# A change to a kernel

A Trainium2 kernel in Tile. Each change is traced through the code before it is run; then its result is given, and at the end why.

## The inputs

From the reference program:

~~~python
D_MODEL = 2048
BATCH = 1
SEQ = 256
DEPTH = 2
DEC_BATCH = 8
DEC_SEQ = 1
PAST_LEN = 2048
PAGE_SIZE = 128
N_EVEN = (DEPTH + 1) // 2
N_ODD = DEPTH // 2
MIX_HALF = D_MODEL // 2
RET_HEADS = 4
RET_DK = MIX_HALF // RET_HEADS
RET_CHUNK = 128
HG_HEADS = 8
HG_DK = MIX_HALF // HG_HEADS
HG_DV = MIX_HALF // HG_HEADS
HG_CHUNK = 64
S5_GROUP = 16
S5_GROUPS = D_MODEL // S5_GROUP
S5_STATE = 64
D_FF = -(-8 * D_MODEL // (3 * 256)) * 256
ROPE_BASE = 10000.0
EPS = 1e-6
kernel_name = "retention_hgrn2_s5_hybrid_step"
~~~

The reference program's inputs, by name, type and shape:

~~~text
x_prompt: float32 [1, 256, 2048]
x_sample: float32 [8, 1, 2048]
state_ret: float32 [1, 8, 4, 256, 256]
state_hgrn: float32 [1, 8, 8, 128, 128]
state_s5_re: float32 [1, 8, 128, 64]
state_s5_im: float32 [1, 8, 128, 64]
attn_norm_g: float32 [1, 2048]
w_in: float32 [1, 2048, 8192]
ret_gn_g: float32 [1, 1024]
hg_lb: float32 [3, 1024]
hg_gn_g: float32 [1, 1024]
w_out: float32 [1, 2048, 2048]
ssm_norm_g: float32 [1, 2048]
s5_lam_re: float32 [1, 128, 64]
s5_lam_im: float32 [1, 128, 64]
s5_log_dt: float32 [1, 128]
s5_b_re: float32 [1, 128, 64, 16]
s5_b_im: float32 [1, 128, 64, 16]
s5_c_re: float32 [1, 128, 16, 64]
s5_c_im: float32 [1, 128, 16, 64]
s5_d: float32 [1, 2048]
w_glu_a: float32 [1, 2048, 2048]
w_glu_b: float32 [1, 2048, 2048]
ffn_norm_g: float32 [2, 2048]
w_ffn_gate: float32 [2, 2048, 5632]
w_ffn_up: float32 [2, 2048, 5632]
w_ffn_down: float32 [2, 5632, 2048]
final_norm_g: float32 [2048]
~~~

## The kernel

This version passes the check below. Parts that the changes do not touch are left out, as marked.

~~~python
from contextlib import ExitStack
import numpy as np
import concourse.bacc as bacc
import concourse.bass as bass
import concourse.tile as tile
from concourse import mybir
from concourse.bass_utils import run_bass_kernel_spmd
F32 = mybir.dt.float32
F32R = mybir.dt.float32r
AF = mybir.ActivationFunctionType
OP = mybir.AluOpType
D = 2048
KT = 16
NP = 256
NS = 8
T = NP + NS
DFF = 5632
FT = DFF // 128
RH = 4
HH = 8
EPS = 1e-6
CHUNKS = ((0, 16), (16, 32), (32, 44))
KPERM = [0, 1, 2, 3, 4, 5, 8, 9, 10, 11, 12, 13, 14, 15, 6, 7]
C_MASK, C_KDEC, C_W = 0, 7 * 64, 7 * 64 + 8
P_G0, P_GF0, P_G1, P_GF1, P_GFIN, P_RGN, P_HGN, P_LB, P_W = 0, 16, 32, 48, 64, 80, 88, 96, 120
class Block:
    def __init__(self, evac, tag="acc", bufs=2):
        self.evac, self.tag, self.bufs = evac, tag, bufs
        self.done = self.total = 0
        self.acc = None
class Unit:
    def __init__(self, blk, ap, rhs):
        self.blk, self.ap, self.rhs = blk, ap, rhs
        self.nk = len(rhs)
        blk.total += self.nk
class Step:
    def __init__(self, ctx, tc):
        self.tc, self.nc = tc, tc.nc
        pool = lambda name, **kw: ctx.enter_context(tc.tile_pool(name=name, bufs=1, **kw))
# ... lines 40 to 44 left out
        self.mx = None
        self.units, self.order, self.active = [], [], []
        self.nd = self.nsp = 0
        self.extra = 0
        self.relief = 0
        self.every = 0
        self.acts = None
        self.hold = None
    def plan(self, segs):
        for u, a, b in segs:
            if a == 0:
                u.idx = len(self.units)
                self.units.append(u)
            self.order.append((u, a, b))
    def plan_blocks(self, blocks):
        for us in blocks:
            self.plan([(u, 0, u.nk) for u in us])
    def load(self, i):
        u = self.units[i]
        u.raw = self.wp.tile([128, 8, 128], F32, name="raw", bufs=4)[:, :u.nk]
        self.nc.sync.dma_start(u.raw, u.ap)
    def split(self, i):
        u = self.units[i]
        u.hi = self.wp.tile([128, 8, 128], F32R, name="whi", bufs=4)[:, :u.nk]
        u.lo = self.wp.tile([128, 8, 128], F32R, name="wlo", bufs=4)[:, :u.nk]
        self.nc.scalar.activation(u.hi, u.raw, AF.Copy)
        e = self.nc.vector
        if self.relief > 0:
            self.relief -= 1
            e = self.nc.gpsimd
        elif self.every and i % self.every == 0:
            e = self.nc.gpsimd
        e.tensor_sub(u.lo, u.raw, u.hi.bitcast(F32))
    def ahead(self, i):
        low = min([i] + [e[0].idx for e in self.order[:4] if not callable(e)])
        n = min(len(self.units), low + 4)
        m = min(len(self.units), low + 8)
        while self.nsp < min(i + 4, n) or self.nd < min(i + 8, m):
            if self.nd < min(self.nsp + 4, m):
                self.load(self.nd)
                self.nd += 1
            else:
                self.split(self.nsp)
                self.nsp += 1
    def stream(self):
        mm = self.nc.tensor.matmul
        while self.order:
            u = self.order.pop(0)
            if callable(u):
                u()
                continue
            u, a, b = u
            self.ahead(u.idx)
            k = u.blk
            if k.acc is None:
                k.acc = self.ps.tile([128, 512], F32, name=k.tag, bufs=k.bufs)[:, :T]
            for j in range(a, b):
                while u.rhs[j]() is None:
                    self.extra += 1
                    self.slot()
# ... lines 105 to 109 left out
            if k.done == k.total:
                if self.hold is None:
                    k.evac(k.acc)
                else:
                    self.hold.append((k.evac, k.acc))
            self.slot()
    def slot(self):
        for g in list(self.active):
            if next(g, "end") == "end":
                self.active.remove(g)
    def drain(self):
        while self.active:
            self.slot()
    def phase(self):
        if self.mx is not None:
            self.mxs.close()
        self.mxs = ExitStack()
        self.mx = self.mxs.enter_context(self.tc.tile_pool(name=f"mx{len(self.units)}", bufs=1))
    def pt(self, tag="t", bufs=2):
        return self.ps.tile([128, 512], F32, name="p" + tag, bufs=bufs)
    def st(self, tag, bufs=1, w=T, dt=F32):
        return self.mx.tile([128, w], dt, name=tag, bufs=bufs)
    def act_set(self, name):
        if self.acts != name:
            self.nc.scalar.preload_act_table_set(name)
        self.acts = name
    def act(self, out, in_, func, **kw):
        if func in (AF.Ln, AF.Exp):
            self.act_set("natural_log_exp_and_others")
        else:
            self.acts = None
        self.nc.scalar.activation(out, in_, func, **kw)
    def rstd(self, out, sq, scale=1.0, w=T, tag=""):
        V = self.nc.vector
        t = self.st("lnt" + tag, 1)[:, :w]
        self.act(t, sq, AF.Ln, scale=scale, bias=self.eps)
        self.act(out, t, AF.Exp, scale=-0.5)
        yield
        V.scalar_tensor_tensor(t, out, -0.5 * scale, out, op0=OP.mult, op1=OP.mult)
        V.scalar_tensor_tensor(t, sq, EPS / scale, t, op0=OP.add, op1=OP.mult)
        yield
        V.scalar_tensor_tensor(out, t, 1.5, out, op0=OP.add, op1=OP.mult)
    def setup(self):
        per, nc = self.per, self.nc
        self.par = per.tile([128, P_W], F32, name="par")
        self.ident = per.tile([128, 128], F32, name="ident")
        self.xh = per.tile([128, KT, T], F32R, name="xh")
        self.xl = per.tile([128, KT, T], F32R, name="xl")
        self.a2h = per.tile([128, KT, T], F32R, name="a2h")
        self.a2l = per.tile([128, KT, T], F32R, name="a2l")
        self.R = per.tile([128, T], F32, name="R")
        self.onesD = per.tile([128, 128], F32, name="onesD")
        nc.vector.memset(self.onesD, 1.0 / D)
        self.eps = per.tile([128, 1], F32, name="eps")
        nc.vector.memset(self.eps, EPS)
        self.xmov = [(lambda kt=kt: (self.xh[:, kt], self.xl[:, kt])) for kt in range(KT)]
    def big(self):
        return self.per.tile([128, KT, T], F32, name="x")
    def operand(self, kt, g):
        gk = self.par[:, g + kt:g + kt + 1]
        self.nc.scalar.activation(self.xh[:, kt], self.x[:, kt], AF.Copy, scale=gk)
        self.nc.vector.scalar_tensor_tensor(self.xl[:, kt], self.x[:, kt], gk, self.xh[:, kt].bitcast(F32),
                                            op0=OP.mult, op1=OP.subtract)
    def square(self, kt, ss):
        if kt == 0:
            self.nc.scalar.activation(ss, self.x[:, kt], AF.Square)
        else:
            sq = self.st("sq", 2)
            self.nc.scalar.activation(sq, self.x[:, kt], AF.Square)
            self.nc.vector.tensor_add(ss, ss, sq)
    def token_rstd(self, ss):
        p = self.pt()
        self.nc.tensor.matmul(p[:, :T], self.onesD, ss, start=True, stop=True)
        yield from self.rstd(self.R, p[:, :T])
    def norm(self, ss):
        self.hold = []
        def run():
            yield from self.token_rstd(ss)
            held, self.hold = self.hold, None
            for f, acc in held:
                f(acc)
        self.active.append(run())
def layer0(S, I, O):
    nc, per, mx = S.nc, S.per, S.mx
    V, A, G, PE = nc.vector, nc.scalar, nc.gpsimd, nc.tensor
    big, operand, square, token_rstd, xmov = S.big, S.operand, S.square, S.token_rstd, S.xmov
    xh, xl, a2h, a2l, R, par, ident = S.xh, S.xl, S.a2h, S.a2l, S.R, S.par, S.ident
    S.x = x = big()
    cst = mx.tile([128, C_W], F32, name="cst")
    ones = {D: S.onesD}
    for n in (1, 256):
        ones[n] = mx.tile([128, 128], F32, name=f"ones{n}")
        V.memset(ones[n], 1.0 / n)
    warm = mx.tile([128, 1], F32, name="warm")
    V.memset(warm, 0.0)
    ready = set()
    amov = [(lambda kt=kt: (a2h[:, kt], a2l[:, kt]) if kt in ready else None) for kt in KPERM]
    cosR = mx.tile([128, T], F32, name="cosR")
    sinR = mx.tile([128, T], F32, name="sinR")
    lb = mx.tile([128, HH], F32, name="lb")
    lb1 = mx.tile([128, HH], F32, name="lb1")
    qz = mx.tile([128, 2, NS, 32], F32, name="qz")
    G.memset(qz, 0.0)
    def finish(kt, a, sg):
        V.tensor_mul(a, a, sg)
        A.activation(a2h[:, kt], a, AF.Copy)
        yield
        V.tensor_sub(a2l[:, kt], a, a2h[:, kt].bitcast(F32))
        ready.add(kt)
    def bcast_rows(v, n, name):
        d = S.dr.tile([128 * n, NS], F32, name=name + "d", bufs=2)
        for i in range(n):
            G.dma_start(d[128 * i:128 * i + 128], v[i][:, NP:T])
        vb = mx.tile([128, 2048], F32, name="vb", bufs=1)[:, :128 * n * NS].rearrange("p (v s) -> p v s", s=NS)
        G.dma_start(vb, bass.AP(tensor=d.tensor, offset=d.offset, ap=[[0, 128], [NS, 128 * n], [1, NS]]))
        return vb
    def qz_fill(t, q):
        for h in range(2):
            V.tensor_copy(qz[:, t, 4 * h:4 * h + 4, h:h + 1],
                          q[:, NP + 4 * h:NP + 4 * h + 4].rearrange("p (s o) -> p s o", o=1))
# ... lines 230 to 243 left out
    def ret_sample(h, H):
        st = {}
        def fetch(t, c):
            st[t, c] = mx.tile([128, 4, 256], F32, name="st", bufs=4)
            G.dma_start(st[t, c], I["sret"][h, t, :, 4 * c:4 * c + 4])
        fetch(0, 0)
        fetch(0, 1)
        while "v1" not in H:
            yield
        vb = bcast_rows([H["v0"], H["v1"]], 2, "vr")
        for _ in range(3):
            yield
        while "kr1" not in H:
            yield
        def update(t, c):
            k, stc = H[f"kr{t}"], st[t, c]
            if c == 0:
                V.tensor_scalar(k[:, NP:], k[:, NP:], 1.0 / 16, None, op0=OP.mult)
            A.activation(stc, stc, AF.Copy, scale=gammas[h])
            for g in range(4):
                s = 4 * c + g
                V.scalar_tensor_tensor(stc[:, g], vb[:, :, s], k[:, NP + s:NP + s + 1], stc[:, g],
                                       op0=OP.mult, op1=OP.add)
        def read(t, c):
            for g in range(4):
                PE.matmul(p[32 * g:32 * g + 32, :256], qz[:, t, 4 * c + g], st[t, c][:, g], start=t == 0 and c == 0,
                          stop=t == 1 and c == 1, tile_position=(0, 32 * g))
            G.dma_start(O["o_sret"][h, t, :, 4 * c:4 * c + 4], st[t, c])
        fetch(1, 0)
        fetch(1, 1)
        for i in range(4):
            update(i // 2, i % 2)
            yield
        while "qr1" not in H:
            yield
        for t in range(2):
# ... lines 280 to 359 left out
    def hg_sample(h, H):
        st = mx.tile([128, NS, 128], F32, name="st", bufs=4)
# ... lines 362 to 365 left out
        for _ in range(3):
# ... lines 367 to 385 left out
    score = [mx.tile([128, 2, 128], F32, name=f"score{i}") for i in range(2)]
# ... lines 387 to 390 left out
    def hg_head(h, H):
# ... lines 392 to 398 left out
        P = {0: f[:, :NP]}
        def decay(l):
            Pv = P[l - 1].rearrange("p (b t) -> p b t", t=2)
            bc = lambda t: Pv[:, :, t:t + 1].to_broadcast([128, NP >> l, 1 << (l - 1)])
            kv, qv = halves(k, l - 1), halves(q, l - 1)
            V.tensor_mul(kv[:, :, 0, :], kv[:, :, 0, :], bc(1))
            V.tensor_mul(qv[:, :, 1, :], qv[:, :, 1, :], bc(0))
            off = NP - (NP >> (l - 1))
            P[l] = pw[:, off:off + (NP >> l)]
            V.tensor_mul(P[l], Pv[:, :, 0], Pv[:, :, 1])
# ... lines 409 to 476 left out
    def in_block(b, evac):
        blk = Block(evac)
        return [Unit(blk, I["w_in"][b, :, 8 * i:8 * i + 8, :], xmov[8 * i:8 * i + 8]) for i in range(2)]
    def rot_first(H, n):
        def f(acc):
            H[n + "c"], H[n + "s"] = H["big"][:, 0], H["big"][:, 1]
            V.tensor_mul(H[n + "c"], acc, cosR)
            V.tensor_mul(H[n + "s"], acc, sinR)
        return f
    def rot_second(H, n):
        def f(acc):
            u1, u2 = H["big"][:, 2], H["big"][:, 3]
            V.tensor_mul(u1, acc, sinR)
            V.tensor_mul(u2, acc, cosR)
            i = 4 if n == "q" else 6
            r0, r1 = H["big"][:, i], H["big"][:, i + 1]
            V.tensor_sub(r0, H[n + "c"], u1)
            V.tensor_add(r1, H[n + "s"], u2)
            H[n + "r0"], H[n + "r1"] = r0, r1
        return f
    def place(H, tag):
        if tag == 8:
            H["big"] = big()
        return H["big"][:, tag] if isinstance(tag, int) else S.st(tag, 2)
    def plain(H, n, tag):
        def f(acc):
            H[n] = place(H, tag)
            V.tensor_mul(H[n], acc, R)
        return f
    def silu(H, n, tag):
        def f(acc):
            t = S.st("pre", 1)
            V.tensor_mul(t, acc, R)
            H[n] = place(H, tag)
            S.act(H[n], t, AF.Silu)
        return f
    def forget(H, h):
        def f(acc):
            t = S.st("pre", 1)
            V.tensor_mul(t, acc, R)
            S.act(t, t, AF.Sigmoid)
            H["f"], H["k"] = S.st("hf", 2), S.st("hk", 2)
            V.tensor_scalar(H["f"], t, lb1[:, h:h + 1], lb[:, h:h + 1], op0=OP.mult, op1=OP.add)
            V.tensor_scalar(H["k"], H["f"], -1.0, 1.0, op0=OP.mult, op1=OP.add)
        return f
    heads, samples = [], []
    def ret_blocks(h):
        H = {}
        heads.append((ret_head, h, H))
        samples.append(ret_sample(h, H))
        return [in_block(16 + 2 * h, plain(H, "v0", 8)), in_block(17 + 2 * h, plain(H, "v1", 9)),
                in_block(8 + 2 * h, rot_first(H, "k")), in_block(9 + 2 * h, rot_second(H, "k")),
                in_block(2 * h, rot_first(H, "q")), in_block(2 * h + 1, rot_second(H, "q")),
                in_block(24 + 2 * h, silu(H, "g0", 10)), in_block(25 + 2 * h, silu(H, "g1", 11))]
    def hg_blocks(h):
        H = {}
        heads.append((hg_head, h, H))
        samples.append(hg_sample(h, H))
        return [in_block(48 + h, plain(H, "v", "hv")), in_block(40 + h, forget(H, h)),
                in_block(32 + h, silu(H, "q", "hq")), in_block(56 + h, silu(H, "g", "hg"))]
# ... lines 537 to 542 left out
    S.plan([(b[0], 0, 8) for b in blocks[:4]] + [(b[1], 0, 8) for b in blocks[:4]])
    S.plan_blocks(blocks[4:])
    SY = nc.sync
    u0 = S.units[0]
    u0.raw = S.wp.tile([128, 8, 128], F32, name="raw", bufs=4)
    u0.hi = S.wp.tile([128, 8, 128], F32R, name="whi", bufs=4)
    u0.lo = S.wp.tile([128, 8, 128], F32R, name="wlo", bufs=4)
# ... lines 550 to 563 left out
    S.nd = 4
    A.activation(warm, warm, AF.Copy)
    for kt in range(0, 8, 2):
# ... lines 567 to 570 left out
    vb = mx.tile([128, 2048], F32, name="vb", bufs=1)
    sp = [vb[:, 2 * T * i:2 * T * i + 2 * T] for i in range(3)]
    def squares(n):
        t = sp[n and 1 + n % 2]
        A.activation(t, x[:, 2 * n:2 * n + 2].rearrange("p a n -> p (a n)"), AF.Square)
        if n:
            G.tensor_add(sp[0], sp[0], t)
# ... lines 578 to 583 left out
    S.nsp = 4
# ... lines 585 to 588 left out
    S.hold = []
# ... lines 590 to 605 left out
        held, S.hold = S.hold, None
        for f, acc in held:
            f(acc)
    def lower_bounds():
        e = mx.tile([128, 4, HH], F32, name="lbe")
# ... lines 611 to 613 left out
        for r in range(3):
            V.tensor_sub(e[:, r], lbv[:, r], e[:, 3])
        S.act(e[:, :3], e[:, :3], AF.Exp)
        V.tensor_add(e[:, 3], e[:, 0], e[:, 1])
        V.tensor_add(e[:, 3], e[:, 3], e[:, 2])
        V.reciprocal(e[:, 3], e[:, 3])
        V.tensor_mul(lb, e[:, 0], e[:, 3])
        V.tensor_scalar(lb1, lb, -1.0, 1.0, op0=OP.mult, op1=OP.add)
    S.active.append(first_norm())
    xin = {}
    def fetch_x(nt):
        if nt < KT:
            xin[nt] = S.st("hv", 2)
            G.dma_start(xin[nt], I["xT"][:, nt])
    state = {"samp": True}
    def mixers():
# ... lines 630 to 632 left out
        for _ in range(4):
            yield
        while todo or mains or tails or samp or samples:
            if samp is None and samples:
                samp = samples.pop(0)
            if samp is not None and next(samp, "end") == "end":
                samp = None
            state["samp"] = samp is not None or samples
            for key in list(tails):
                if next(tails[key], "end") == "end":
                    del tails[key]
            if mains:
# ... lines 645 to 650 left out
                else:
                    mains.append((key, g))
            if not mains and todo:
                fn, h, H = todo[0]
                if ("qr1" if fn is ret_head else "q") in H:
# ... lines 656 to 658 left out
                    next(mains[0][1])
                    mains.append(mains.pop(0))
                    if not todo:
                        fetch_x(0)
                        fetch_x(1)
            yield
    S.every = 8
    S.active.append(mixers())
    def out_first(nt, g, ss):
        def f(acc):
            if nt == 0:
                S.x = big()
            V.tensor_add(S.x[:, nt], xin.pop(nt), acc)
            fetch_x(nt + 2)
            if nt == KT - 1:
                operand(nt, g)
                square(nt, ss)
            else:
                S.active.append(next_operand(nt, g, ss))
        return f
    def next_operand(nt, g, ss):
        yield
        operand(nt, g)
        square(nt, ss)
    ss1 = per.tile([128, T], F32, name="ssx", bufs=2)
# ... lines 684 to 688 left out
    def sampled():
        while state["samp"]:
            S.slot()
    for i, b in enumerate(ob[:6]):
        if i == 5:
            S.order.append(sampled)
        S.plan([(b[0], 0, 8)])
        if i in (0, 1, 2, 3):
            S.order.append(S.slot)
    S.plan([(b[1], i, j) for i, j in ((0, 4), (4, 6), (6, 8)) for b in ob[:4]])
    S.plan([(b[1], 0, 8) for b in ob[4:6]])
# ... lines 700 to 703 left out
MAGIC = 12582912.0
def cmul(V, o, a, b, t):
    V.tensor_mul(t[0], a[0], b[0])
    V.tensor_mul(t[1], a[1], b[1])
    yield
    V.tensor_sub(o[0], t[0], t[1])
    V.tensor_mul(t[0], a[0], b[1])
    yield
    V.tensor_mul(t[1], a[1], b[0])
    V.tensor_add(o[1], t[0], t[1])
    yield
def s5_tables(S, I):
    nc = S.nc
    V, A, G, PE = nc.vector, nc.scalar, nc.gpsimd, nc.tensor
    outer, inner = ExitStack(), ExitStack()
    mo = outer.enter_context(S.tc.tile_pool(name="s5o", bufs=1))
    mp = [inner.enter_context(S.tc.tile_pool(name="s5i", bufs=1))]
    new = lambda name, shape, bufs=1, dt=F32: mp[0].tile(shape, dt, name=name, bufs=bufs)
    keep = lambda name, shape: mo.tile(shape, F32, name=name)
    col = lambda name: new(name, [128, 64])
    prm = new("prm", [128, 3, 64])
    G.dma_start(prm, I["s5p"])
    dg, dcol = keep("dg", [128, 2, KT]), keep("dcol", [128, KT])
    G.dma_start(dg, I["s5dk"])
    G.tensor_mul(dcol, dg[:, 0], dg[:, 1])
    mask16 = keep("mask16", [128, 16])
    G.dma_start(mask16, I["mask16"])
    lr, li, ld = prm[:, 0], prm[:, 1], prm[:, 2]
    S.every = 3
    ts, tt, stt = V.tensor_scalar, V.tensor_tensor, V.scalar_tensor_tensor
    yield
    def vexp(x, e, em1):
        xc, k, r, p, s2 = (col(f"e{i}") for i in range(5))
        ts(xc, x, -87.0, 88.0, op0=OP.max, op1=OP.min)
        ts(k, xc, 1.4426950408889634, None, op0=OP.mult)
        ts(k, k, MAGIC, None, op0=OP.add)
        ts(k, k, -MAGIC, None, op0=OP.add)
        stt(r, k, -LN2H, xc, op0=OP.mult, op1=OP.add)
        stt(r, k, -LN2L, r, op0=OP.mult, op1=OP.add)
        yield
        ts(p, r, 1.0 / 40320, None, op0=OP.mult)
        for i in (5040, 720, 120, 24, 6, 2, 1):
            stt(p, p, 1.0 / i, r, op0=OP.add, op1=OP.mult)
            if i == 120:
                yield
        yield
        ts(k, k, 127.0, 8388608.0, op0=OP.add, op1=OP.mult)
        ki = new("ki", [128, 64], 1, mybir.dt.int32)
        V.tensor_copy(ki, k)
        s2 = ki.bitcast(F32)
        V.tensor_mul(p, p, s2)
        if e is not None:
            V.tensor_add(e, p, s2)
        if em1 is not None:
            ts(k, s2, -1.0, None, op0=OP.add)
            V.tensor_add(em1, p, k)
        yield
# ... lines 761 to 784 left out
    def double(s, cm):
        stt(p, cm, 1.0, s, op0=OP.add, op1=OP.mult)
        stt(cm, s, -2.0, s, op0=OP.mult, op1=OP.mult)
        ts(s, p, 2.0, None, op0=OP.mult)
# ... lines 789 to 793 left out
    G.memset(pw[:, 1, :, 0:1], 0.0)
    one = lambda v: v.rearrange("p (n o) -> p n o", o=1)
    ar, ai, am1 = col("ar"), col("ai"), col("am1")
    V.tensor_mul(am1, E, cm)
# ... lines 798 to 826 left out
    for _ in range(3):
# ... lines 828 to 845 left out
    mp[0] = inner.enter_context(S.tc.tile_pool(name="s5k", bufs=1))
    def rotations():
# ... lines 848 to 851 left out
        n = 1
        while n < 32:
            ts(cc, cm, 1.0, None, op0=OP.add)
            V.tensor_mul(p, cc, cc)
# ... lines 856 to 867 left out
            else:
                w = min(n, 8)
                for off in range(0, n, w):
                    t = [new(f"rt{i}", [128, 64, 8])[:, :, :w] for i in range(2)]
                    bc = lambda v: one(v).to_broadcast([128, 64, w])
                    yield from cmul(V, [rot[:, i, :, n + off:n + off + w] for i in range(2)],
                                    [rot[:, i, :, off:off + w] for i in range(2)], (bc(cc), bc(s)), t)
# ... lines 875 to 884 left out
    for i in range(2):
        G.memset(bz[i], 0.0)
        G.memset(kp[i], 0.0)
    S.wb, S.wc, S.bn = [], [], []
    exp4 = lambda v, n: v.rearrange("p q (o c) -> p q o c", o=1).to_broadcast([128, 4, n, 16])
    pow4 = lambda v, n: v.rearrange("p q (e o) -> p q e o", o=1).to_broadcast([128, 4, n, 16])
    def coefs(kt):
        bc = new("bc", [128, 5, 4, 16], 2)
        G.dma_start(bc, I["s5t"][kt])
        return bc
    def through(kt, Tt, W):
# ... lines 896 to 898 left out
        for q in range(4):
            for i in range(2):
                PE.matmul(p[32 * q:32 * q + 32, :128], Bz[:, i, q].rearrange("p r c -> p (r c)"),
                          Tt[:, i, q, :8].rearrange("p e c -> p (e c)"), start=i == 0, stop=i == 1,
                          tile_position=(0, 32 * q))
        A.activation(Kp[:, 112:], p[:, :128], AF.Copy)
# ... lines 905 to 908 left out
        d = S.dr.tile([128, 8, 256], F32, name=f"wb{kt}", bufs=1)
        S.wb.append(d)
        w = new("wbt", [128, 1024])
        wv = w.rearrange("p (q r i s) -> p i q r s", q=4, r=2, i=2)
        for i in range(2):
            p = S.pt()
            for q in range(4):
                PE.transpose(p[:, 128 * q:128 * q + 128], W[:, i, q].rearrange("p j c -> p (j c)"), S.ident)
            A.activation(wv[:, i], p.rearrange("p (q r s) -> p q r s", q=4, r=2), AF.Copy)
            yield
        for j in range(8):
            G.dma_start(d[16 * j:16 * j + 16, :, 128:].rearrange("c g x -> g c x"),
                        Kp[:, 16 * (7 - j):16 * (7 - j) + 128])
        G.dma_start(d[:, :, :128], w.rearrange("p (g x) -> p g x", g=8))
        if kt % 4 == 0:
            S.bn.append(S.dr.tile([128, 4, 128], F32, name=f"bn{kt // 4}", bufs=1))
        for q in range(4):
            G.dma_start(S.bn[-1][32 * q:32 * q + 32, kt % 4].rearrange("(c r) x -> c r x", r=2),
                        w[112:, 256 * q:256 * q + 256].rearrange("c (r x) -> c r x", r=2))
    S.every = 4
    pend = []
    def tick(turn=False):
        for g in list(pend):
            if next(g, "end") == "end":
                pend.remove(g)
        if turn:
            next(turns, None)
    for kt in range(KT):
# ... lines 937 to 947 left out
        for _ in cmul(G, [bb[:, i] for i in range(2)], [bc[:, i] for i in range(2)], c2, tm):
# ... lines 949 to 951 left out
        C, P = [exp4(bc[:, 2 + i], 9) for i in range(2)], [pow4(pw[:, i, q4], 9) for i in range(2)]
        Tt = new("T", [128, 2, 4, 9, 16], 2)
        scratch = lambda n: [new(f"t{i}", [128, 4, 9, 16])[:, :, :n] for i in range(2)]
        t = scratch(9)
        V.tensor_mul(t[0], C[0], P[0])
# ... lines 957 to 960 left out
        yield
        V.tensor_add(Tt[:, 0], t[0], t[1])
        tick()
        yield
# ... lines 965 to 970 left out
        yield
        V.tensor_sub(Tt[:, 1], t[0], t[1])
        tick()
        yield
        Bz = bz[kt % 2]
        for h in range(2):
            A.activation(Bz[64 * h:64 * h + 64, :, :, h], bb[64 * h:64 * h + 64], AF.Copy)
        d = S.dr.tile([128, 2, 4, 128], F32, name=f"wc{kt}", bufs=1)
        G.dma_start(d, Tt[:, :, :, 1:9].rearrange("p r q e c -> p r q (e c)"))
        S.wc.append(d)
        tick(True)
        yield
        W = new("W", [128, 2, 4, 8, 16])
        B, P = [exp4(bb[:, i], 8) for i in range(2)], [pow4(fall[:, i, q4], 8) for i in range(2)]
        t = scratch(8)
# ... lines 986 to 997 left out
        yield
        pend.append(through(kt, Tt, W))
    while pend:
        tick(True)
        yield
    S.k0 = S.dr.tile([128, KT, 16], F32, name="k0d", bufs=1)
    G.dma_start(S.k0, k0)
    for _ in turns:
        yield
    inner.close()
    inner = ExitStack()
    mp[0] = inner.enter_context(S.tc.tile_pool(name="s5h", bufs=1))
    cts = {}
    def fetch_ct(kt):
        if kt < KT:
            cts[kt] = new("ct", [128, 4, 128], 2)
            G.dma_start(cts[kt], I["s5c"][:, kt:kt + 4])
    fetch_ct(0)
    pa = S.pt()
    PE.transpose(pa[:64, :128], rar, S.ident)
    PE.transpose(pa[:64, 128:256], rai, S.ident)
    at = new("at", [64, 256])
    A.activation(at, pa[:64, :256], AF.Copy)
    ad = S.dr.tile([2, 4, 2, KT, 64], F32, name="ad", bufs=1)
    for r in range(2):
        for h in range(2):
            G.dma_start(ad[r, :, h].rearrange("q k x -> k q x"), at[:, 128 * r + 64 * h:128 * r + 64 * h + 64])
    yield
    S.ah = S.dr.tile([64, KT, 2, 64], F32, name="ah", bufs=1)
    py = S.pt("o", 1)
    mask2 = new("mask2", [128, 2])
    G.dma_start(mask2, I["mask2"])
    for h in range(2):
        a8 = new("a8", [64, 2, 8, 64])
        for r in range(2):
            G.dma_start(a8[:, r], bass.AP(tensor=ad.tensor, offset=ad.offset + 8192 * r + 512 * h,
                                          ap=[[1024, 8], [0, 8], [1, 512]]))
        h0 = new("h0", [64, 2, 8, 64])
        G.dma_start(h0, I["s5h"][:, :, 8 * h:8 * h + 8])
        for _ in range(3):
            yield
        t = [new(f"rt{i}", [64, 8, 64]) for i in range(2)]
        ah = new("ah", [64, 8, 2, 64])
        yield from cmul(V, [ah[:, :, r] for r in range(2)], [a8[:, r] for r in range(2)],
                        [h0[:, r] for r in range(2)], t)
        G.dma_start(S.ah[:, 8 * h:8 * h + 8], ah)
        yield
        for b in range(2):
            kt = 8 * h + 4 * b
            ct = cts.pop(kt)
            fetch_ct(kt + 4)
            A.activation(ct[64:], ct[64:], AF.Copy, scale=-1.0)
            yield
            pa = S.pt()
            for k in range(4):
                PE.transpose(pa[:, 64 * k:64 * k + 64], ah[:, 4 * b + k].rearrange("p r s -> p (r s)"), S.ident[:64, :64])
            hT = new("hT", [128, 256])
            A.activation(hT, pa[:, :256], AF.Copy)
            yield
            for k in range(4):
                o = 16 * (kt + k)
                for q in range(4):
                    PE.matmul(py[32 * q:32 * q + 32, o:o + 16], ct[:, k, 32 * q:32 * q + 32],
                              hT[:, 64 * k + 16 * q:64 * k + 16 * q + 16], start=True, stop=True,
                              tile_position=(0, 32 * q))
# ... lines 1063 to 1069 left out
    S.tables = True
def s5(S, I, O, ss, zready):
    nc, per, wp = S.nc, S.per, S.wp
    V, A, G, PE, SY = nc.vector, nc.scalar, nc.gpsimd, nc.tensor, nc.sync
    while not S.tables:
        yield
    pool = ExitStack()
    mp = pool.enter_context(S.tc.tile_pool(name="s5m", bufs=1))
    new = lambda name, shape, bufs=1: mp.tile(shape, F32, name=name, bufs=bufs)
    flat = lambda v: v.rearrange("p a b -> p (a b)")
    wcs = [new(f"wcs{i}", [128, 1024]) for i in range(8)]
    WB = {}
    ring = lambda name, dt: wp.tile([128, 8, 128], dt, name=name, bufs=4)
    def load_wb(kt, hs=(0, 1)):
        for h in hs:
# ... lines 1085 to 1094 left out
            else:
                o = {(1, 1): 12, (10, 0): 12, (10, 1): 0, (11, 0): 0, (11, 1): 4, (12, 0): 4, (12, 1): 8, (13, 0): 8, (13, 1): 12}[kt, h]
                t = flat((S.a2h, S.a2l)[h][:, o:o + 4].bitcast(F32))[:, :1024]
            WB[kt, h] = t.rearrange("p (g x) -> p g x", g=4)
            SY.dma_start(WB[kt, h], S.wb[kt][:, 4 * h:4 * h + 4])
    def load_wc(kt):
        if kt < KT:
            SY.dma_start(wcs[kt % 8], S.wc[kt].rearrange("p i q x -> p (i q x)"))
    for _ in range(4):
        yield
    for kt in range(2, 6):
# ... lines 1106 to 1120 left out
    for kt in range(KT):
# ... lines 1122 to 1125 left out
    fin = new("fin", [128, 2, 64])
    while S.X is None:
        yield
    for kt in range(2):
# ... lines 1130 to 1134 left out
    yield
    while S.nd < len(S.units):
        yield
    for kt in range(6, 8):
        load_wb(kt)
    while S.nsp < len(S.units):
        yield
    for kt in range(8, 10):
# ... lines 1143 to 1159 left out
    for _ in S.rstd(rj, ms, w=40):
        pass
    S.act_set("gelu_apprx_tanh_and_others")
    U, X = S.U, S.X
    Hb = [X[:, 1056 * i:1056 * i + 1056].rearrange("p (r a n) -> p r a n", r=2, a=16) for i in range(2)]
    tm = X[:, 3136:4160].rearrange("p (r x) -> p r x", r=2)
    def scale(e, a, b):
        u = U[:, a:b].rearrange("p k r (q n) -> p (k r q) n", q=4)
        e.tensor_mul(u, u, rj[:, :32].rearrange("p (o n) -> p o n", o=1).to_broadcast([128, 8 * (b - a), 32]))
# ... lines 1169 to 1176 left out
    def products(kb, ks=range(4)):
        for k in ks:
            p = S.pt()
            v = p.rearrange("p (b r x) -> p b r x", b=4, r=2)
            for r in range(2):
                for q in range(4):
                    PE.matmul(v[32 * q:32 * q + 32, :, r], U[:, 4 * kb + k, r, 32 * q:32 * q + 32],
                              WB[4 * kb + k, q // 2][:, 2 * (q % 2) + r].rearrange("p (b x) -> p b x", b=4),
                              start=r == 0, stop=True, tile_position=(0, 32 * q), skip_group_check=True)
            if k % 2 == 0:
                sB[kb, k // 2] = flat(ring("wlo", F32R).bitcast(F32))
            A.activation(sB[kb, k // 2][:, 512 * (k % 2):512 * (k % 2) + 512], p, AF.Copy)
    def to_states(kb, ks=range(4)):
        if 0 in ks:
            pT[kb] = [S.pt("a", 2) for _ in range(2)]
        for k in ks:
            for i in range(2):
                o = 512 * (k % 2) + 128 * i
                PE.transpose(pT[kb][i][:, 128 * k:128 * k + 128], sB[kb, k // 2][:, o:o + 128], S.ident)
    def inject(kb):
        pc[kb] = [S.pt("o", 1), S.pt("s", 1)]
        for r in range(2):
            for i in range(2):
                o = pc[kb][r][:, 256 * i:256 * i + 256].rearrange("p (k b x) -> p k b x", k=2, b=2)
                v = sB[kb, i].rearrange("p (k b r x) -> p k b r x", k=2, b=4, r=2)[:, :, 2:, r]
                if kb == 0:
                    PE.matmul(o, S.ident, v, start=i == 0, stop=True, skip_group_check=True)
                else:
                    A.activation(o, v, AF.Copy)
    mags = {}
    def multipliers(kb):
        mags[kb] = new("magx", [128, 16, 32])
        A.activation(mags[kb], S.mag8[:, 16 * kb:16 * kb + 16].rearrange("p (a o) -> p a o", o=1).to_broadcast([128, 16, 32]),
                     AF.Copy)
        G.memset(mags[kb][:, :, 0:1], 0.0)
    H = {}
    def turn(kb, a=0, b=512):
        if a == 0:
            H[kb, "w"] = [S.ps.tile([128, 512], F32, name="acc", bufs=2) if kb < 3 else S.pt() for _ in range(2)]
        c, s = (flat(S.rot[:, i, 16 * kb:16 * kb + 16])[:, a:b] for i in range(2))
        p = [v[:, a:b] for v in pT[kb]]
        w0, w1, t0, t1 = [v[:, a:b] for v in H[kb, "w"]] + [tm[:, i, a:b] for i in range(2)]
        V.tensor_mul(w0, p[0], c)
        V.tensor_mul(t0, p[1], s)
        V.tensor_mul(w1, p[1], c)
        V.tensor_mul(t1, p[0], s)
        V.tensor_add(w0, w0, t0)
        V.tensor_sub(w1, w1, t1)
# ... lines 1225 to 1240 left out
    def outputs(kb):
        for k in range(4):
            W = wcs[(4 * kb + k) % 8].rearrange("p (i q x) -> p i q x", i=2, q=4)
# ... lines 1244 to 1255 left out
    def activate(kb):
        for i in range(2):
            zs[kb, i] = new("zs", [128, 512], 2)
            for r in range(2):
                A.activation(zs[kb, i].rearrange("p (y r) -> p r y", r=2)[:, r], pc[kb][r][:, 256 * i:256 * i + 256],
                             AF.Gelu_apprx_tanh)
    def features(kb):
        for i in range(2):
            zt = new("zt", [128, 512], 2)
            V.transpose(zt, zs[kb, i])
            for k in range(2):
                kt = 4 * kb + 2 * i + k
                v = lambda t: t[:, kt, :NP].rearrange("p (n j) -> p j n", j=8)
                src = zt[:, 256 * k:256 * k + 256].rearrange("p (j n) -> p j n", j=8)
                A.activation(v(S.a2h), src, AF.Copy)
                (G if kb < 3 else V).tensor_sub(v(S.a2l), src, v(S.a2h).bitcast(F32))
    def sample():
        p = S.pt()
        for kt in range(KT):
# ... lines 1275 to 1291 left out
        A.activation(ys, ys, AF.Gelu_apprx_tanh)
        v = lambda t: t[:, :, NP:]
        A.activation(v(S.a2h), ys, AF.Copy)
        yield
        V.tensor_sub(v(S.a2l), ys, v(S.a2h).bitcast(F32))
    smp = sample()
    more = lambda: next(smp, None)
    multipliers(0)
    products(0, (0, 1, 2))
# ... lines 1301 to 1306 left out
    for kt in range(4):
# ... lines 1308 to 1343 left out
    for _ in range(2):
# ... lines 1345 to 1360 left out
def sample_states(S, I, O):
    nc = S.nc
    flat = lambda v: v.rearrange("p a b -> p (a b)")
    pool = ExitStack()
    mp = pool.enter_context(S.tc.tile_pool(name="s5s", bufs=1))
    mask8 = mp.tile([128, 8], F32, name="mask8")
    nc.sync.dma_start(mask8, I["mask8"])
    for kb in range(4):
        ah, bn = mp.tile([64, 4, 128], F32, name="ah"), mp.tile([128, 4, 128], F32, name="bn")
        nc.sync.dma_start(ah, S.ah[:, 4 * kb:4 * kb + 4].rearrange("p k r s -> p k (r s)"))
        nc.sync.dma_start(bn, S.bn[kb])
        um = mp.tile([128, 4, 8, NS], F32, name="um")
        nc.gpsimd.tensor_mul(um, mask8.rearrange("p (a g o) -> p a g o", a=1, o=1).to_broadcast([128, 4, 8, NS]),
                             S.us[:, 4 * kb:4 * kb + 4].rearrange("p k (o s) -> p k o s", o=1).to_broadcast(
                                 [128, 4, 8, NS]))
        for _ in range(4):
            yield
        p = S.pt()
        for k in range(4):
            nc.tensor.matmul(p[:64, 128 * k:128 * k + 128], flat(um[:, k]), bn[:, k], start=True, stop=True)
        nc.vector.tensor_add(flat(ah), flat(ah), p[:64])
        nc.sync.dma_start(O["o_s5s"][:, 4 * kb:4 * kb + 4], ah)
        yield
    pool.close()
def out_block(ap, mov, ev, n=2):
    blk = Block(ev)
    w = len(mov) // n
    return [Unit(blk, ap[:, w * i:w * i + w], mov[w * i:w * i + w]) for i in range(n)]
def ffn(S, I, layer, after):
    V, A = S.nc.vector, S.nc.scalar
    R = S.R
    hmov = [(lambda k=k: (S.a2h[:, k], S.a2l[:, k])) for k in range(KT)]
    def gate(H):
        def f(acc):
            t, H["s"] = S.st("pre", 2), S.st("sg", 2)
            V.tensor_mul(t, acc, R)
            S.act(H["s"], t, AF.Silu)
        return f
    def up(H, k):
        def f(acc):
            t = S.st("up", 2)
            V.tensor_mul(t, acc, R)
            V.tensor_mul(t, t, H["s"])
            A.activation(S.a2h[:, k], t, AF.Copy)
            V.tensor_sub(S.a2l[:, k], t, S.a2h[:, k].bitcast(F32))
        return f
    def down(nt, last):
        def f(acc):
            V.tensor_add(S.x[:, nt], S.x[:, nt], acc)
            if last:
                after(nt)
        return f
    blocks = []
    for a, b in CHUNKS:
        for k in range(a, b):
            H = {}
            blocks += [out_block(I["w_gu"][layer, k, 0], S.xmov, gate(H)),
                       out_block(I["w_gu"][layer, k, 1], S.xmov, up(H, k - a))]
        for nt in range(KT):
            blocks.append(out_block(I["w_dn"][layer, nt, :, a:b], hmov[:b - a], down(nt, b == FT)))
    S.plan_blocks(blocks)
def glu(S, I, zready, after):
    V, A = S.nc.vector, S.nc.scalar
    zmov = [(lambda k=k: (S.a2h[:, k], S.a2l[:, k]) if k in zready else None) for k in range(KT)]
    def lin(H):
        def f(acc):
            H["a"] = S.st("pre", 2)
            A.activation(H["a"], acc, AF.Copy)
        return f
    def sig(H, nt):
        def f(acc):
            t = S.st("sg", 2)
            S.act(t, acc, AF.Sigmoid)
            V.tensor_mul(t, t, H["a"])
            V.tensor_add(S.x[:, nt], S.x[:, nt], t)
            after(nt)
        return f
    pairs = []
    for nt in range(KT):
        H = {}
        pairs.append([out_block(I["w_glu"][nt, 0], zmov, lin(H)), out_block(I["w_glu"][nt, 1], zmov, sig(H, nt))])
    first = pairs[0] + pairs[1]
    for b in pairs[1]:
        b[0].blk.tag = "pa"
    S.plan([(b[0], 0, 8) for b in first] + [(b[1], 0, 4) for b in first] + [(b[1], 4, 8) for b in first])
    for p in pairs[2:]:
        S.plan_blocks(p)
def build(ctx, tc, I, O):
    S = Step(ctx, tc)
# ... lines 1450 to 1452 left out
    ssx = lambda: S.per.tile([128, T], F32, name="ssx", bufs=2)
    def into_norm(g, ss):
        def after(nt):
            S.operand(nt, g)
            S.square(nt, ss)
        return after
    zready = set()
    S.tables, S.X = False, None
    ss = layer0(S, I, O)
    ss1 = []
    def into_ffn0():
        S.drain()
        S.phase()
        S.mag8 = S.mx.tile([128, 64], F32, name="mag8")
        S.rot = S.mx.tile([128, 2, 64, 32], F32, name="rot")
        S.y0 = S.mx.tile([128, KT, NS], F32, name="y0")
        S.us = S.mx.tile([128, KT, NS], F32, name="us")
        ss1.append(ssx())
        S.norm(ss)
        S.active.append(early())
    gen = s5(S, I, O, ss1, zready)
    def early():
        yield from s5_tables(S, I)
        for v in gen:
            if v == "last":
                return
            yield
    def rows(nt):
        if nt == 0:
            S.act_set("natural_log_exp_and_others")
            S.U = S.per.tile([128, KT, T], F32, name="xh").rearrange("p a b -> p (a b)")[:, :4096].rearrange(
                "p (k r n) -> p k r n", k=KT, r=2)
            S.X = S.per.tile([128, KT, T], F32, name="xl").rearrange("p a b -> p (a b)")
        t = S.X[:, 2112 + 256 * (nt % 4):2112 + 256 * (nt % 4) + 256]
        nc.vector.transpose(t.rearrange("p (j c) -> p j c", j=8), S.x[:, nt, :NP].rearrange("p (n j) -> p j n", j=8))
        yield
        yield
        p = S.pt()
        for r in range(2):
            nc.tensor.transpose(p[:, 128 * r:128 * r + 128], t[:, r::2], S.ident)
        nc.scalar.activation(S.U[:, nt].rearrange("p r n -> p (r n)"), p[:, :256], AF.Copy)
    def after_ffn0(nt):
        if nt < KT - 1:
            S.square(nt, ss1[0])
        else:
            S.last = S.st("sq", 2)
            nc.scalar.activation(S.last, S.x[:, nt], AF.Square)
        g = rows(nt)
        next(g)
        S.active.append(g)
    S.order.append(into_ffn0)
    ffn(S, I, 0, after_ffn0)
    S.stream()
    S.drain()
    S.wide = S.units[-1].lo
    ss2 = ssx()
    def after_glu(nt):
        if nt == 0:
            S.xh = S.per.tile([128, KT, T], F32R, name="xh")
            S.xl = S.per.tile([128, KT, T], F32R, name="xl")
        S.operand(nt, P_GF1)
        S.square(nt, ss2)
    ss3, y = [], []
    def into_ffn1():
        ss3.append(ssx())
        S.norm(ss2)
        S.active.append(sample_states(S, I, O))
    def after_all(nt):
        if nt == KT - 3:
            S.act_set("natural_log_exp_and_others")
        if nt == 0:
            y.append(S.per.tile([128, KT, T], F32, name="xh"))
        if nt < KT - 1:
            S.square(nt, ss3[0])
        else:
            S.last = S.st("sq", 2)
            nc.scalar.activation(S.last, S.x[:, nt], AF.Square)
        nc.scalar.activation(y[0][:, nt], S.x[:, nt], AF.Copy, scale=S.par[:, P_GFIN + nt:P_GFIN + nt + 1])
    glu(S, I, zready, after_glu)
    for v in gen:
        if v == "glu":
            break
    S.active.append(gen)
    S.order.append(into_ffn1)
    ffn(S, I, 1, after_all)
    S.stream()
# ... lines 1539 to 1541 left out
    for _ in S.rstd(S.R, p[:, :T]):
        pass
    y = y[0]
    for a, b, e in ((0, 1, nc.vector), (1, 2, nc.vector), (2, 4, nc.vector), (4, 6, nc.gpsimd), (6, 8, nc.vector),
                    (8, 10, nc.vector), (10, 12, nc.gpsimd), (12, 14, nc.vector), (14, 16, nc.vector)):
        e.tensor_mul(y[:, a:b], y[:, a:b], S.R.rearrange("p (o n) -> p o n", o=1).to_broadcast([128, b - a, T]))
        nc.sync.dma_start(O["o_y"][:, a:b], y[:, a:b])
    S.mxs.close()
def host(inputs):
    f = lambda n: np.asarray(inputs[n])
    A = {}
    perm = np.arange(D).reshape(64, 2, 16).transpose(0, 2, 1).reshape(-1)
# ... lines 1554 to 1556 left out
    def wblk(w, k, n):
        return np.ascontiguousarray(w.reshape(k, 128, n, 128).transpose(2, 1, 0, 3))
    A["w_in"] = wblk(f("w_in")[0][perm], KT, 64)
    A["w_out"] = wblk(f("w_out")[0].reshape(KT, 128, D)[KPERM].reshape(D, D)[:, perm], KT, KT)
    col = lambda v: v.reshape(-1, 128).T
    A["par"] = np.ascontiguousarray(np.concatenate(
        [col(f("attn_norm_g")[0][perm]), col(f("ffn_norm_g")[0][perm]), col(f("ssm_norm_g")[0][perm]), col(f("ffn_norm_g")[1][perm]),
# ... lines 1564 to 1587 left out
    A["w_glu"] = np.stack([wblk(f("w_glu_a")[0][perm][:, perm], KT, KT), wblk(f("w_glu_b")[0][perm][:, perm], KT, KT)], 1)
    pair = lambda v: np.moveaxis(v.reshape(64, 2, 64, *v.shape[2:]), 0, 2).reshape(128, 64, *v.shape[2:])
    ld = np.broadcast_to(f("s5_log_dt")[0][:, None], (128, 64))
    A["s5p"] = np.ascontiguousarray(np.stack([pair(v) for v in (f("s5_lam_re")[0], f("s5_lam_im")[0], ld)], 1))
# ... lines 1592 to 1598 left out
    A["s5c"] = np.ascontiguousarray(np.stack(cT).reshape(2, KT, 4, 2, 64, 16).transpose(0, 4, 1, 2, 5, 3).reshape(128, KT, 128))
    h0 = np.stack([f("state_s5_re")[0], f("state_s5_im")[0]]).reshape(2, NS, KT, 8, 64)
    A["s5h"] = np.ascontiguousarray(h0.transpose(3, 1, 0, 2, 4).reshape(64, 2, KT, 64))
    A["mask16"] = (t[:, None] % 16 == np.arange(16)).astype(np.float32)
    A["mask2"] = (t[:, None] % 2 == np.arange(2)).astype(np.float32)
# ... lines 1604 to 1606 left out
OUT = {"o_sret": (RH, 2, 128, NS, 256), "o_shg": (HH, 128, NS, 128), "o_pret": (RH, 2, 128, 256), "o_phg": (HH, 128, 128),
       "o_s5p": (128, 2, 64), "o_s5s": (64, KT, 128), "o_y": (128, KT, T)}
def kernel(**inputs):
    arrays = host(inputs)
    nc = bacc.Bacc("TRN2", target_bir_lowering=False, num_devices=1)
    I = {n: nc.dram_tensor(n, a.shape, mybir.dt.from_np(a.dtype), kind="ExternalInput").ap() for n, a in arrays.items()}
    O = {n: nc.dram_tensor(n, s, F32, kind="ExternalOutput").ap() for n, s in OUT.items()}
# ... lines 1614 to 1627 left out
~~~

## The check

Each version is built for the chip and then run in the instruction-level simulator with its race detector on. The run must end, and the outputs must be finite and agree with the reference within bounds. A version can fail by a data race, a semaphore race, a deadlock, NaN or inf, wrong values, a read of memory that it has not written, or a refusal by the build. The simulator fills memory that was never written with NaN and refuses most reads of bytes that still belong to an earlier tile. Tile gives a tile its slot at its first write; tiles of one tag take their slots in the order in which the code first writes them, while other ready work may be reordered; a deadlock over slots is found when the kernel is built. The race detector takes semaphore waits and drains, with what follows from them, as order. Queue order serves between TensorE's matmuls and transposes, except in the row-tile case below; on another engine it does not order a compute instruction's write after an earlier compute instruction's read, whatever the distance. It also counts as data races, when nothing orders them, two engines on one PSUM bank and 32-partition quadrant, reads included; two matmuls from different row tiles of one tiling mode into one bank and quadrant; and two Pool instructions in which different Q7 cores both read or both write the same 16 partitions, the cores being counted from each operand's start partition. A wait on an engine's compute instruction covers its earlier compute instructions. Most reads of SBUF or PSUM bytes last written under another tensor's name are refused, padding included.

## Change 1, to the kernel above

~~~diff
--- before.py
+++ after.py
@@ -50,6 +50,7 @@
         self.every = 0
         self.acts = None
         self.hold = None
+        self.later = []
     def plan(self, segs):
         for u, a, b in segs:
             if a == 0:
@@ -95,6 +96,7 @@
                 continue
             u, a, b = u
             self.ahead(u.idx)
+            self.flush()
             k = u.blk
             if k.acc is None:
                 k.acc = self.ps.tile([128, 512], F32, name=k.tag, bufs=k.bufs)[:, :T]
@@ -113,11 +115,16 @@
                 else:
                     self.hold.append((k.evac, k.acc))
             self.slot()
+    def flush(self):
+        later, self.later = self.later, []
+        for f in later:
+            f()
     def slot(self):
         for g in list(self.active):
             if next(g, "end") == "end":
                 self.active.remove(g)
     def drain(self):
+        self.flush()
         while self.active:
             self.slot()
     def phase(self):
@@ -188,6 +195,7 @@
             held, self.hold = self.hold, None
             for f, acc in held:
                 f(acc)
+                self.flush()
         self.active.append(run())
 def layer0(S, I, O):
     nc, per, mx = S.nc, S.per, S.mx
@@ -729,7 +737,7 @@
     mask16 = keep("mask16", [128, 16])
     G.dma_start(mask16, I["mask16"])
     lr, li, ld = prm[:, 0], prm[:, 1], prm[:, 2]
-    S.every = 3
+    S.every = 0
     ts, tt, stt = V.tensor_scalar, V.tensor_tensor, V.scalar_tensor_tensor
     yield
     def vexp(x, e, em1):
@@ -916,16 +924,16 @@
                 PE.transpose(p[:, 128 * q:128 * q + 128], W[:, i, q].rearrange("p j c -> p (j c)"), S.ident)
             A.activation(wv[:, i], p.rearrange("p (q r s) -> p q r s", q=4, r=2), AF.Copy)
             yield
+        yield
         for j in range(8):
-            G.dma_start(d[16 * j:16 * j + 16, :, 128:].rearrange("c g x -> g c x"),
+            nc.sync.dma_start(d[16 * j:16 * j + 16, :, 128:].rearrange("c g x -> g c x"),
                         Kp[:, 16 * (7 - j):16 * (7 - j) + 128])
-        G.dma_start(d[:, :, :128], w.rearrange("p (g x) -> p g x", g=8))
+        nc.sync.dma_start(d[:, :, :128], w.rearrange("p (g x) -> p g x", g=8))
         if kt % 4 == 0:
             S.bn.append(S.dr.tile([128, 4, 128], F32, name=f"bn{kt // 4}", bufs=1))
         for q in range(4):
-            G.dma_start(S.bn[-1][32 * q:32 * q + 32, kt % 4].rearrange("(c r) x -> c r x", r=2),
+            nc.sync.dma_start(S.bn[-1][32 * q:32 * q + 32, kt % 4].rearrange("(c r) x -> c r x", r=2),
                         w[112:, 256 * q:256 * q + 256].rearrange("c (r x) -> c r x", r=2))
-    S.every = 4
     pend = []
     def tick(turn=False):
         for g in list(pend):
@@ -976,7 +984,7 @@
         for h in range(2):
             A.activation(Bz[64 * h:64 * h + 64, :, :, h], bb[64 * h:64 * h + 64], AF.Copy)
         d = S.dr.tile([128, 2, 4, 128], F32, name=f"wc{kt}", bufs=1)
-        G.dma_start(d, Tt[:, :, :, 1:9].rearrange("p r q e c -> p r q (e c)"))
+        nc.sync.dma_start(d, Tt[:, :, :, 1:9].rearrange("p r q e c -> p r q (e c)"))
         S.wc.append(d)
         tick(True)
         yield
@@ -1003,6 +1011,8 @@
     S.k0 = S.dr.tile([128, KT, 16], F32, name="k0d", bufs=1)
     G.dma_start(S.k0, k0)
     for _ in turns:
+        yield
+    for _ in range(4):
         yield
     inner.close()
     inner = ExitStack()
@@ -1010,9 +1020,10 @@
     cts = {}
     def fetch_ct(kt):
         if kt < KT:
-            cts[kt] = new("ct", [128, 4, 128], 2)
+            cts[kt] = new("ct", [128, 4, 128], 4)
             G.dma_start(cts[kt], I["s5c"][:, kt:kt + 4])
-    fetch_ct(0)
+    for kt in range(0, KT, 4):
+        fetch_ct(kt)
     pa = S.pt()
     PE.transpose(pa[:64, :128], rar, S.ident)
     PE.transpose(pa[:64, 128:256], rai, S.ident)
@@ -1027,15 +1038,20 @@
     py = S.pt("o", 1)
     mask2 = new("mask2", [128, 2])
     G.dma_start(mask2, I["mask2"])
+    a8s, h0s = [], []
     for h in range(2):
-        a8 = new("a8", [64, 2, 8, 64])
+        a8 = new("a8", [64, 2, 8, 64], 2)
         for r in range(2):
             G.dma_start(a8[:, r], bass.AP(tensor=ad.tensor, offset=ad.offset + 8192 * r + 512 * h,
                                           ap=[[1024, 8], [0, 8], [1, 512]]))
-        h0 = new("h0", [64, 2, 8, 64])
+        h0 = new("h0", [64, 2, 8, 64], 2)
         G.dma_start(h0, I["s5h"][:, :, 8 * h:8 * h + 8])
-        for _ in range(3):
-            yield
+        a8s.append(a8)
+        h0s.append(h0)
+    for _ in range(6):
+        yield
+    for h in range(2):
+        a8, h0 = a8s[h], h0s[h]
         t = [new(f"rt{i}", [64, 8, 64]) for i in range(2)]
         ah = new("ah", [64, 8, 2, 64])
         yield from cmul(V, [ah[:, :, r] for r in range(2)], [a8[:, r] for r in range(2)],
@@ -1045,7 +1061,6 @@
         for b in range(2):
             kt = 8 * h + 4 * b
             ct = cts.pop(kt)
-            fetch_ct(kt + 4)
             A.activation(ct[64:], ct[64:], AF.Copy, scale=-1.0)
             yield
             pa = S.pt()
@@ -1394,16 +1409,18 @@
         def f(acc):
             t, H["s"] = S.st("pre", 2), S.st("sg", 2)
             V.tensor_mul(t, acc, R)
-            S.act(H["s"], t, AF.Silu)
+            S.later.append(lambda: S.act(H["s"], t, AF.Silu))
         return f
     def up(H, k):
         def f(acc):
             t = S.st("up", 2)
             V.tensor_mul(t, acc, R)
             V.tensor_mul(t, t, H["s"])
-            A.activation(S.a2h[:, k], t, AF.Copy)
-            V.tensor_sub(S.a2l[:, k], t, S.a2h[:, k].bitcast(F32))
+            S.later.append(lambda: parts(k, t))
         return f
+    def parts(k, t):
+        A.activation(S.a2h[:, k], t, AF.Copy)
+        V.tensor_sub(S.a2l[:, k], t, S.a2h[:, k].bitcast(F32))
     def down(nt, last):
         def f(acc):
             V.tensor_add(S.x[:, nt], S.x[:, nt], acc)
@@ -1487,6 +1504,8 @@
         nc.vector.transpose(t.rearrange("p (j c) -> p j c", j=8), S.x[:, nt, :NP].rearrange("p (n j) -> p j n", j=8))
         yield
         yield
+        if nt < KT - 1:
+            yield
         p = S.pt()
         for r in range(2):
             nc.tensor.transpose(p[:, 128 * r:128 * r + 128], t[:, r::2], S.ident)
~~~

### Trace

1. The hunks, in the order of the diff.
   - `Step` gains `self.later`. `stream` calls `flush` after `ahead`, `drain` calls it first, and `norm` calls it after each held evacuation.
   - `S.every = 3` becomes 0 and `S.every = 4` goes, so splits go to Vector during the tables unless `relief` is positive.
   - `through` gains one yield. Its DMAs (`d`, `S.bn`) and the `wc` store move from Pool to SP.
   - Four yields come before `inner.close()`.
   - `ct` gets 4 slots and all fetches come first. `a8` and `h0` get 2 slots and both halves are loaded before 6 yields.
   - `gate` defers Silu, and `up` defers the writes of `a2h`/`a2l` to `parts`.
   - `rows` gains a third yield for nt below 15.

2. Does the deferred Silu precede its reader? The gate's evacuation runs after its second unit and appends Silu. The next unit is the first of the up block: `ahead`, `flush`, then its matmuls. `V.tensor_mul(t, t, H["s"])` comes only after the second up unit. For k=0, 1 and the last, 43, the writer is therefore traced before the reader. Each f has its own `H` and `t`, so the lambda cannot pick up another block's. `parts` is a local of `ffn` and is bound before any call.

3. Does holding break this? With `self.hold` a list, stream evacuations append `(evac, acc)`. `run` takes them in order, and `f(acc)` is followed by `self.flush()`. A held gate then has its Silu traced before a held up multiplies. After that `hold` is None and step 2 applies.

4. Are `a2h` and `a2l` written before the down matmuls? In the first chunk the last up is k=15, and its `parts` is pending. The next unit is the first down unit, and `flush` stands before its `mm` calls. The middle chunk is the same; in the last one k-a is 11 and `hmov[:12]` follows. The other way round, the next chunk's write of `a2h[:, 0]` comes after all 32 down units of the chunk before. At the end of `ffn` the last blocks are down blocks, which append nothing. `into_ffn0` is called before any flush of its turn, but it drains, and `layer0` appends nothing in printed lines.

5. Can slots deadlock, since `ahead` comes before `flush`? At the first down unit i, `ahead` may split up to i+3, whose `whi` slot is that of unit i-1, an up unit reading `xmov`. Those matmuls are already traced and need no pending `parts`. The Scalar queue then has split copies before `parts`, and none of them waits for unit i. For `pre`, `sg` and `up`, with two slots each, the pending access is flushed one unit later, before a next tile of the tag. No cycle.

6. Splits on Vector: `e.tensor_sub(u.lo, u.raw, u.hi.bitcast(F32))` already runs on Vector for most units, with SBUF operands all starting at partition 0. `self.every and ...` guards the modulus by zero. This closes.

7. `through`: does the extra yield let `wbt` (one slot) be claimed by through(kt+1) before through(kt) has read it? Lines 896-898 and 905-908 are left out; let y be the yields before `w`. `w` is first written at resume y+1; the old generator finished at resume y+3, the new one at y+4. Printed ticks per kt are three: after `Tt[:, 0]`, after `Tt[:, 1]`, and `tick(True)`. Lines left out can only add ticks. through(kt+1) is appended T≥3 ticks later, so its write falls at tick T+y+1 ≥ y+4 of through(kt)'s count. On an equal tick, `for g in list(pend)` runs the older first, so the DMA reads are traced before the new tile's write. It closes with no margin on printed lines, but it closes.

8. `Kp`: two buffers are cleared by the `range(2)` loop. If taken by kt parity (the line is left out), through(kt+2) starts at tick 2T+1 ≥ 7, against a finish at y+4. That needs y ≤ 3, which four hidden lines hardly exceed. `W` is read by the transposes, which stand before the new yield, so its last read does not move. `S.bn[-1]`: kt=3 stores before kt=4 appends, since the older generator leads by step 7's ticks.

9. Are the moved DMAs legal on SP? The printed tiles `w`, `Tt`, `d`, `S.bn` and `wc` are F32, so no cast on those; `Kp`'s allocation is left out. The Trainium skill reserves cast and accumulate for the Pool path, and these do neither as printed. The store to `d[..., 128:]` has 512-byte runs, 128 of them, far below 65,535 per engine. The Kp source is `[128, 128]` with partitions in dim 0, so no later SBUF dim is written as a partition step. `nc = S.nc` is in scope. The later `load_wb` reads `S.wb` on SP too; queue order would not order them, but Tile tracks the DRAM tile and waits on completion. A DMA waiting for Scalar on the SP queue holds weight loads back, yet its producers are traced earlier, so no cycle.

10. The s5h part. `cts` is filled with 0, 4, 8, 12 and popped as 8h+4b, the same keys, four slots for four tiles. `a8` and `h0` have two slots for two tiles each. Each `a8` reads `ad` after all four `ad` stores are traced; the hand-built access carries `ad.tensor`, as the h=0 read did. `rt` and `ah` keep one slot: the transposes and the store of h=0 are traced before h=1's first `cmul` write.

11. Space. Growth is 4 KiB for `ct`, 4 for `a8`, 4 for `h0`. The printed s5h tiles come to 8+1+8+8+4+4+1, about 34 KiB, plus a mask. The closed `inner` held `T` 9 KiB, `W` 4, `wbt` 4, `t` 4.5, `bc` 2.5, `rt` 4, and bz, kp and columns besides, in the same stack position. The total is not formable, but the peak earlier at that place appears no lower.

12. The yields before `inner.close()` only delay. If tables end later, `while S.X is None` and the `S.nd`, `S.nsp` waits only pass sooner, and `S.drain()` finishes the generator.

13. `rows`: the staging at `2112 + 256 * (nt % 4)` is rewritten four blocks on. nt=10 now ends in the slot after block 11's evacuation, well before block 14's write. nt=14 now ends in block 15's last slot, one slot before nt=15, which is unchanged. Could `scale` read row 14 first? Its `rj` stems from lines 1143-1159, left out. In that slot `early` is ahead of row 14, but row 15 still arrives one slot later and any full-row use already had to wait for it. On printed lines nothing reads row 14 between.

14. Forecast: no certain fault emerges. The riskiest access is the later read of `wbt` by the SP stores; the three printed ticks with the oldest generator first close it. Remaining doubt lies in the hidden lines around `scale`, `Kp` and space. A pass is expected.

Verdict before the run: it passes the check (chance of passing: 82 in 100).

### Result

The version passed the check. It also gave the right result on a Trainium2 chip.

## Why change 1 passed

A near version read memory that it had not written, or went out of bounds:

~~~text
RuntimeError: Attempt to read data for sbuf tensor sg_7196 (id: 833) accessed memory that's potentially conflicting with
  - st_5607 (line 251, 
~~~

From that version to this one:

~~~diff
--- before.py
+++ after.py
@@ -97,4 +97,5 @@
             u, a, b = u
             self.ahead(u.idx)
+            self.flush()
             k = u.blk
             if k.acc is None:
@@ -115,13 +116,15 @@
                     self.hold.append((k.evac, k.acc))
             self.slot()
-    def slot(self):
+    def flush(self):
         later, self.later = self.later, []
         for f in later:
             f()
+    def slot(self):
         for g in list(self.active):
             if next(g, "end") == "end":
                 self.active.remove(g)
     def drain(self):
-        while self.active or self.later:
+        self.flush()
+        while self.active:
             self.slot()
     def phase(self):
@@ -193,4 +196,5 @@
             for f, acc in held:
                 f(acc)
+                self.flush()
         self.active.append(run())
 def layer0(S, I, O):
~~~

The weak place is the first gate and up pair after `S.norm(ss)`. While `self.hold` is a list, the gate waits in it. `run` takes three resumes: counted on the printed `self.slot()` calls, its third falls in the slot after the first up unit, so the gate alone is held. Its `f(acc)` only appends the Silu that writes `H["s"]`. Here `self.flush()` after `f(acc)` issues it at once; the `self.flush()` after `self.ahead(u.idx)` would still precede the second up unit's matmuls. Then `V.tensor_mul(t, t, H["s"])` follows its writer.

The near version emptied `later` only at the start of `slot`. A Silu appended inside that slot waited for the next, which `stream` calls only after the up's evacuation. So `sg` was read unwritten, in bytes last held by `st`, likely the `mx.tile` in `ret_sample`; the message names `sg_7196` and `st_5607`, not the reading instruction. Removing either flush alone is not run.

The rule, from the check's text and the message: most reads of SBUF or PSUM bytes last written under another tensor's name are refused. That Tile takes dependencies from the traced order rests on its description.

The trace in hindsight. The forecast was right. Steps 2 and 3 decided it, though step 14 named the `wbt` stores as riskiest instead of the deferred Silu. Step 2's account does not fit k=0, whose gate is held until the slot after the first up unit; its conclusion stands there by the flush in `norm`. Step 8 is false in "four hidden lines": the print leaves out seven lines of `through`, 896 to 898 and 905 to 908, and its bound on y is a guess about them. Steps 11 and 13 also lean on left-out code, for the space peak and the first reader of row 14. The pass settles those doubts for the check, as it does the ticks of step 7; the chip run gave the right result too.

To carry over. When a producer is moved into a deferred list, check at every place that calls the consumer, held evacuations run inside a slot included, that the list is emptied between the append and the consumer's read.
